# A change to a kernel

A Trainium2 kernel in Tile. Each change is traced through the code before it is run; then its result is given, and at the end why.

## The inputs

From the reference program:

~~~python
D_MODEL = 2048
BATCH = 1
SEQ = 256
DEPTH = 1
CHUNK = 64
NORM_EPS = 1e-6
GDN_HEADS = 8
GDN_HEAD_DIM = 128
GDN_WIDTH = GDN_HEADS * GDN_HEAD_DIM
GDN_CONV = 4
ATT_HEADS = 8
ATT_HEAD_DIM = 128
ATT_WIDTH = ATT_HEADS * ATT_HEAD_DIM
ATT_LEFT_CHUNKS = 8
BAND = (ATT_LEFT_CHUNKS + 1) * CHUNK
REL_MAX = 256
REL_SIZE = REL_MAX + CHUNK
D_FF = 5504
IN_SPLIT = (GDN_WIDTH, GDN_WIDTH, GDN_WIDTH, GDN_WIDTH, GDN_HEADS, GDN_HEADS,
            ATT_WIDTH, ATT_WIDTH, ATT_WIDTH, D_MODEL, D_MODEL)
IN_WIDTH = sum(IN_SPLIT)
kernel_name = "hybrid_gdn_chunkattn_macaron_block"
_drawn_inputs = setup_inputs
def setup_inputs(seed: int = 0) -> dict:
    key = jax.random.key(seed)
    ks = jax.random.split(key, 24)
    f32 = jnp.float32
    L = DEPTH
    nrm = lambda k, shape, fan_in: jax.random.normal(k, shape, f32) * (fan_in ** -0.5)
    gain = lambda k, shape: 1.0 + 0.02 * jax.random.normal(k, shape, f32)
    dt = jnp.exp(jax.random.uniform(ks[8], (L, GDN_HEADS), f32, math.log(1e-3), math.log(1e-1)))
    return {
        "x": jax.random.normal(ks[0], (BATCH, SEQ, D_MODEL), f32),
        "ffn1_norm": gain(ks[1], (L, D_MODEL)),
        "ffn1_w_gate": nrm(ks[2], (L, D_MODEL, D_FF), D_MODEL),
        "ffn1_w_up": nrm(ks[3], (L, D_MODEL, D_FF), D_MODEL),
        "ffn1_w_down": nrm(ks[4], (L, D_FF, D_MODEL), D_FF),
        "mix_norm": gain(ks[5], (L, D_MODEL)),
        "w_in": nrm(ks[6], (L, D_MODEL, IN_WIDTH), D_MODEL),
        "gdn_conv": nrm(ks[7], (L, GDN_CONV, 3 * GDN_WIDTH), GDN_CONV),
        "gdn_A_log": jnp.log(jax.random.uniform(ks[9], (L, GDN_HEADS), f32, 1.0, 16.0)),
        "gdn_dt_bias": dt + jnp.log(-jnp.expm1(-dt)),
        "gdn_out_norm": gain(ks[10], (L, GDN_HEAD_DIM)),
        "att_q_norm": gain(ks[11], (L, ATT_HEAD_DIM)),
        "att_k_norm": gain(ks[12], (L, ATT_HEAD_DIM)),
        "att_rel_bias": 0.1 * jax.random.normal(ks[13], (L, ATT_HEADS, REL_SIZE), f32),
        "w_branch_gdn": nrm(ks[14], (L, GDN_WIDTH, D_MODEL), GDN_WIDTH),
        "w_branch_att": nrm(ks[15], (L, ATT_WIDTH, D_MODEL), ATT_WIDTH),
        "w_out": nrm(ks[16], (L, D_MODEL, D_MODEL), D_MODEL),
        "ffn2_norm": gain(ks[17], (L, D_MODEL)),
        "ffn2_w_gate": nrm(ks[18], (L, D_MODEL, D_FF), D_MODEL),
        "ffn2_w_up": nrm(ks[19], (L, D_MODEL, D_FF), D_MODEL),
        "ffn2_w_down": nrm(ks[20], (L, D_FF, D_MODEL), D_FF),
    }
def setup_inputs(seed=0):
    import zlib
    import numpy as np
    out = dict(_drawn_inputs(seed))
    spreads = {}
    factors = {'ffn1_norm': 5.903,
     'mix_norm': 5.132,
     'gdn_out_norm': 8.0,
     'att_q_norm': 8.0,
     'att_k_norm': 8.0,
     'att_rel_bias': 29.238,
     'ffn2_norm': 22.304}
    for name, (base, spread) in spreads.items():
        noise = np.random.default_rng([zlib.crc32(name.encode()), seed]).standard_normal(out[name].shape)
        drawn = base * np.exp(spread * noise) if base else spread * noise
        out[name] = __import__('jax').numpy.asarray(drawn.astype(out[name].dtype))
    for name, factor in factors.items():
        out[name] = (out[name] * factor).astype(out[name].dtype)
    return out
~~~

## The kernel

This version passes the check below.

~~~python
import math
from contextlib import ExitStack
from itertools import chain
import numpy as np
import concourse.bass as bass
import concourse.tile as tile
from concourse import mybir
from concourse._compat import with_exitstack
F32 = mybir.dt.float32
F32R = mybir.dt.float32r
AF = mybir.ActivationFunctionType
ALU = mybir.AluOpType
AX = mybir.AxisListType
P = 128
T = 256
D = 2048
KD = D // P
FF = 5504
KF = FF // P
H = 8
W = H * P
EPS = 1e-6
BIG = 1e30
NB = 18
B32 = 32
ZG = (352, 352, 336)
@with_exitstack
def block_kernel(ctx: ExitStack, tc: tile.TileContext, a: dict, out: bass.AP):
    nc = tc.nc
    PS = bass.MemoryType.PSUM
    cp = ctx.enter_context(tc.tile_pool(name="const", bufs=1))
    hp = ctx.enter_context(tc.tile_pool(name="heap", bufs=NB))
    wp = ctx.enter_context(tc.tile_pool(name="wts", bufs=3))
    tp = ctx.enter_context(tc.tile_pool(name="tmp", bufs=2))
    sp = ctx.enter_context(tc.tile_pool(name="small", bufs=1))
    accp = ctx.enter_context(tc.tile_pool(name="acc", bufs=4, space=PS))
    corep = ctx.enter_context(tc.tile_pool(name="core", bufs=4, space=PS))
    def heap(shape, dt, name):
        return hp.tile(shape, dt, tag="h", name=name)
    def acc_bank(name):
        return accp.tile([P, 512], F32, tag="acc", name=name)
    def core_bank(name):
        return corep.tile([P, 512], F32, tag="core", name=name)
    def f32(ap):
        return ap.bitcast(F32)
    x_blk = []
    for b in range(2):
        t = heap([P, 8, T], F32, f"x{b}")
        for q in range(2):
            nc.sync.dma_start(t[:, 4 * q : 4 * q + 4, :], a["x"][:, 8 * b + 4 * q : 8 * b + 4 * q + 4, :])
        x_blk.append(t)
    def x(k):
        return x_blk[k // 8][:, k % 8, :]
    vec = cp.tile([P, a["vec"].shape[1]], F32, name="vec")
    nc.scalar.dma_start(vec, a["vec"])
    cst = cp.tile([P, 6, P], F32, name="cst")
    nc.scalar.dma_start(cst, a["cst"])
    ident, upper, lower, m_lo, m_up, ones = (cst[:, i, :] for i in range(6))
    hd = cp.tile([P, 2, H], F32, name="hd")
    nc.scalar.dma_start(hd, a["hd"].partition_broadcast(P))
    vcol = lambda i: vec[:, i : i + 1]
    V_N = (0, KD, 2 * KD)
    V_CONV = 3 * KD
    V_QN, V_KN, V_ON = (V_CONV + 96 + i for i in range(3))
    def rsqrt(dst, v, n, nm):
        s = tp.tile([P, T], F32, name=f"rs_s{nm}", tag="su", bufs=4)[:, :n]
        r = tp.tile([P, T], F32, name=f"rs_r{nm}", tag="su", bufs=4)[:, :n]
        nc.scalar.activation(s, v, AF.Sqrt)
        nc.vector.reciprocal(r, s)
        nc.vector.tensor_mul(s, r, r)
        nc.vector.tensor_mul(s, s, v)
        nc.vector.tensor_scalar(s, s, -0.5, 1.5, op0=ALU.mult, op1=ALU.add)
        nc.vector.tensor_mul(dst, r, s)
    class Xr:
        def __init__(self, nm, wi):
            self.nm, self.wi = nm, wi
            self.blk = []
            self.acc = sp.tile([P, T], F32, name=f"ssq{nm}", tag="ssq", bufs=1)
        def add(self, k):
            if k % 4 == 0:
                self.blk.append(heap([P, 4, 2, T], F32R, f"xr{self.nm}_{k}"))
            b = self.blk[-1][:, k % 4]
            w = vcol(V_N[self.wi] + k)
            nc.scalar.activation(b[:, 0, :], x(k), AF.Copy, scale=w)
            nc.vector.scalar_tensor_tensor(
                b[:, 1, :], x(k), w, f32(b[:, 0, :]), op0=ALU.mult, op1=ALU.subtract
            )
        def square(self, k):
            if k == 0:
                nc.gpsimd.tensor_mul(self.acc, x(k), x(k))
            else:
                sq = tp.tile([P, T], F32, name=f"sq{self.nm}_{k}", tag="sq")
                nc.gpsimd.tensor_mul(sq, x(k), x(k))
                nc.gpsimd.tensor_add(self.acc, self.acc, sq)
        def finish(self):
            ps = core_bank(f"nps{self.nm}")
            nc.tensor.matmul(ps[:, 0:T], ones, self.acc, start=True, stop=True)
            v = tp.tile([P, T], F32, name=f"nv{self.nm}", tag="su", bufs=4)
            nc.vector.tensor_scalar(v, ps[:, 0:T], 1.0 / D, EPS, op0=ALU.mult, op1=ALU.add)
            self.rb = sp.tile([P, T], F32, name=f"rb{self.nm}", tag="rb", bufs=2)
            rsqrt(self.rb, v, T, f"n{self.nm}")
        def by_token(self):
            ps = core_bank(f"nbs{self.nm}")
            self.rn = sp.tile([P, 2], F32, name=f"rn{self.nm}", tag="rn")
            for t in range(2):
                nc.tensor.transpose(ps[:, t * P : (t + 1) * P], self.rb[:, t * P : (t + 1) * P], ident)
                nc.vector.tensor_copy(self.rn[:, t : t + 1], ps[:, t * P : t * P + 1])
        def mov(self, k):
            return self.blk[k // 4][:, k % 4]
    uid = [0]
    def load_split(src, n):
        uid[0] += 1
        raw = wp.tile([P, 1024], F32, tag="raw", name=f"raw{uid[0]}", bufs=4)
        nc.sync.dma_start(raw[:, :n], src)
        wh = wp.tile([P, 1024], F32R, tag="wh", name=f"wh{uid[0]}")
        wl = wp.tile([P, 1024], F32R, tag="wl", name=f"wl{uid[0]}")
        nc.scalar.copy(wh[:, :n], raw[:, :n])
        nc.vector.tensor_sub(wl[:, :n], raw[:, :n], f32(wh[:, :n]))
        return wh, wl
    def run(gen):
        for _ in gen:
            pass
    def weave(core, fill):
        for n in core:
            for _ in range(n):
                next(fill, None)
    def gemm_t(ps, src, kt, mov):
        run(gemm_steps(ps, src, kt, mov))
    def gemm_steps(ps, src, kt, mov):
        k = 0
        for o in range(0, kt * P, 1024):
            n = min(1024, kt * P - o)
            wh, wl = load_split(src[:, o : o + n], n)
            for j in range(n // P):
                mv = mov(k)
                nc.tensor.matmul(
                    ps, wh[:, j * P : (j + 1) * P], mv.rearrange("p a t -> p (a t)"),
                    start=(k == 0), stop=False, skip_group_check=True,
                )
                nc.tensor.matmul(
                    ps[:, 0:T], wl[:, j * P : (j + 1) * P], mv[:, 0, :],
                    start=False, stop=(k == kt - 1), skip_group_check=True,
                )
                k += 1
            if k < kt:
                yield
    def gemm_n(pss, src, kt, mov, n):
        run(gemm_n_steps(pss, src, kt, mov, n))
    def gemm_n_steps(pss, src, kt, mov, n):
        per = 1024 // n
        k = 0
        for o in range(0, kt, per):
            c = min(per, kt - o)
            wh, wl = load_split(src[:, o * n : (o + c) * n], c * n)
            for j in range(c):
                mv = mov(k)
                whj, wlj = (w[:, j * n : (j + 1) * n] for w in (wh, wl))
                for t in range(2):
                    hi = mv[:, 0, t * P : (t + 1) * P]
                    lo = mv[:, 1, t * P : (t + 1) * P]
                    st, en = k == 0, k == kt - 1
                    nc.tensor.matmul(pss[t][:, :n], hi, whj, start=st, stop=False)
                    nc.tensor.matmul(pss[t][:, :n], hi, wlj, start=False, stop=False)
                    nc.tensor.matmul(pss[t][:, :n], lo, whj, start=False, stop=en)
                k += 1
            if k < kt:
                yield
    def gather(ps, nm):
        lo = tp.tile([P, T], F32, name=f"lo{nm}", tag="lo", bufs=3)
        nc.scalar.copy(lo, ps[:, T:])
        s = tp.tile([P, T], F32, name=f"su{nm}", tag="su", bufs=4)
        nc.vector.tensor_add(s, ps[:, 0:T], lo)
        return s
    def split_to(hi, lo, src):
        nc.scalar.copy(hi, src)
        nc.vector.tensor_sub(lo, src, f32(hi))
    def ffn(nm, xr, wg, wu, wd, after):
        hid = []
        for c in range(KF):
            if c % 4 == 0:
                hid.append(heap([P, 4, 2, T], F32R, f"hid{nm}_{c}"))
            pg = acc_bank(f"pg{nm}_{c}")
            gemm_t(pg, wg[c], KD, xr.mov)
            pu = acc_bank(f"pu{nm}_{c}")
            gemm_t(pu, wu[c], KD, xr.mov)
            if c == 0:
                xr.finish()
            g = gather(pg, f"g{nm}_{c}")
            nc.vector.tensor_mul(g, g, xr.rb)
            nc.scalar.activation(g, g, AF.Silu)
            u = gather(pu, f"u{nm}_{c}")
            nc.vector.tensor_mul(u, u, xr.rb)
            nc.vector.tensor_mul(u, u, g)
            hb = hid[-1][:, c % 4]
            split_to(hb[:, 0, :], hb[:, 1, :], u)
        for d in range(KD):
            ps = acc_bank(f"pd{nm}_{d}")
            gemm_t(ps, wd[d], KF, lambda k: hid[k // 4][:, k % 4])
            lo = tp.tile([P, T], F32, name=f"dl{nm}_{d}", tag="lo", bufs=3)
            nc.scalar.activation(lo, ps[:, T:], AF.Copy, scale=0.5)
            nc.vector.scalar_tensor_tensor(x(d), ps[:, 0:T], 0.5, x(d), op0=ALU.mult, op1=ALU.add)
            nc.vector.tensor_add(x(d), x(d), lo)
            if after:
                after.add(d)
                after.square(d)
            else:
                nc.sync.dma_start(out[:, d, :], x(d))
    def attention_project(xr, ab):
        nat = {nm: heap([P, 2, H, P], F32, f"att_{nm}") for nm in "qkv"}
        flat = nat["v"].rearrange("p t h d -> p t (h d)")
        c0 = 0
        for g, n in enumerate(ZG):
            pss = [acc_bank(f"pav{g}{t}") for t in range(2)]
            gemm_n(pss, a["wv"][:, c0 * KD : (c0 + n) * KD], KD, xr.mov, n)
            m = min(n, W - c0)
            for t in range(2):
                sc = xr.rn[:, t : t + 1]
                nc.scalar.activation(flat[:, t, c0 : c0 + m], pss[t][:, :m], AF.Copy, scale=sc)
                if m < n:
                    nc.scalar.activation(
                        ab[:, :, t, :], pss[t][:, m:n].rearrange("p (i h) -> p i h", i=2), AF.Copy, scale=sc
                    )
            c0 += n
        for i, nm in enumerate("qk"):
            for g in range(2):
                pss = [acc_bank(f"pa{nm}{g}{t}") for t in range(2)]
                gemm_n(pss, a["wa"][2 * i + g], KD, xr.mov, 512)
                for t in range(2):
                    nc.scalar.activation(
                        nat[nm][:, t, 4 * g : 4 * g + 4, :], pss[t].rearrange("p (h d) -> p h d", h=4),
                        AF.Copy, scale=xr.rn[:, t : t + 1],
                    )
        return nat
    def attention(nat, ob):
        bias = heap([P, 2, H, P], F32, "att_bias")
        nc.sync.dma_start(bias, a["bias"])
        nc.vector.memset(bias[0:64, 0, :, 64:128], -BIG)
        ss = sp.tile([P, 2, 2, H], F32, name="att_ss")
        for i, nm in enumerate("qk"):
            sqb = heap([P, 2, H, P], F32, f"asq{nm}")
            for t in range(2):
                sq = sqb[:, t]
                nc.scalar.activation(sq, nat[nm][:, t], AF.Square)
                nc.vector.reduce_sum(ss[:, i, t, :], sq, axis=AX.X)
                yield 1
        v = sp.tile([P, 2, 2, H], F32, name="att_v")
        nc.vector.tensor_scalar(v, ss, 1.0 / P, EPS, op0=ALU.mult, op1=ALU.add)
        r = sp.tile([P, 2, 2, H], F32, name="att_r")
        flat = lambda t: t.rearrange("p i t h -> p (i t h)")
        rsqrt(flat(r), flat(v), 32, "att")
        nc.vector.tensor_scalar_mul(r[:, 0], r[:, 0], P**-0.5)
        qk = sp.tile([P, 1], F32, name="att_qk")
        nc.vector.tensor_mul(qk, vcol(V_QN), vcol(V_KN))
        tr = {}
        yield 1
        for i, nm in enumerate("qk"):
            for t in range(2):
                nc.vector.tensor_mul(
                    nat[nm][:, t], nat[nm][:, t], r[:, i, t, :].unsqueeze(2).to_broadcast([P, H, P])
                )
            tr[nm] = heap([P, H, T], F32, f"att_{nm}T")
            for t in range(2):
                for g in range(2):
                    ps = core_bank(f"atr{nm}{t}{g}")
                    for j in range(4):
                        nc.tensor.transpose(ps[:, j * P : (j + 1) * P], nat[nm][:, t, 4 * g + j, :], ident)
                    dst = tr[nm][:, 4 * g : 4 * g + 4, t * P : (t + 1) * P]
                    src = ps.rearrange("p (h d) -> p h d", h=4)
                    if nm == "q":
                        nc.vector.tensor_scalar_mul(dst, src, qk)
                    else:
                        nc.scalar.copy(dst, src)
                    yield 1
        qT, kT, vn = tr["q"], tr["k"], nat["v"]
        scr = heap([P, 4, 4 * P], F32, "att_scr")
        it = 0
        for t in range(2):
            nk = (t + 1) * P
            hn = 4 // (t + 1)
            for h0 in range(0, H, hn):
                tag = f"{t}_{h0}"
                ps = core_bank(f"as{tag}")
                psv = ps.rearrange("p (h k) -> p h k", h=hn)
                for j in range(hn):
                    nc.tensor.matmul(
                        psv[:, j, :], qT[:, h0 + j, t * P : (t + 1) * P], kT[:, h0 + j, 0:nk], start=True, stop=True
                    )
                s = scr[:, it % 2].rearrange("p (h k) -> p h k", h=hn)
                ptT = scr[:, 2 + it % 2].rearrange("p (h a k) -> p h a k", h=hn, k=P)
                it += 1
                if t == 0:
                    nc.vector.tensor_add(s, psv, bias[:, 0, h0 : h0 + hn, :])
                else:
                    for j in range(2):
                        nc.vector.tensor_add(
                            s[:, :, j * P : (j + 1) * P], psv[:, :, j * P : (j + 1) * P], bias[:, 1 - j, h0 : h0 + hn, :]
                        )
                mx = sp.tile([P, hn], F32, name=f"mx{tag}", tag="mx", bufs=3)
                nc.vector.tensor_reduce(mx, s, axis=AX.X, op=ALU.max, negate=True)
                den = sp.tile([P, hn], F32, name=f"den{tag}", tag="den", bufs=3)
                for j in range(hn):
                    nc.scalar.activation(
                        s[:, j, :], s[:, j, :], AF.Exp, bias=mx[:, j : j + 1], accum_out=den[:, j : j + 1]
                    )
                nc.vector.reciprocal(den, den)
                for j in range(hn):
                    nc.vector.tensor_scalar_mul(s[:, j, :], s[:, j, :], den[:, j : j + 1])
                yield 1
                pt = core_bank(f"apt{tag}")
                sv = s.rearrange("p h (a k) -> p (h a) k", k=P)
                for j in range(4):
                    nc.tensor.transpose(pt[:, j * P : (j + 1) * P], sv[:, j, :], ident)
                nc.scalar.copy(scr[:, 2 + (it - 1) % 2], pt)
                yield 1
                po = core_bank(f"ao{tag}")
                for j in range(hn):
                    for b in range(t + 1):
                        nc.tensor.matmul(
                            po[:, j * P : (j + 1) * P], vn[:, b, h0 + j, :], ptT[:, j, b, :],
                            start=(b == 0), stop=(b == t),
                        )
                dst = ob[h0 // 4][:, h0 % 4 : h0 % 4 + hn, :, t * P : (t + 1) * P]
                src = po[:, 0 : hn * P].rearrange("p (h k) -> p h k", h=hn)
                split_to(dst[:, :, 0, :], dst[:, :, 1, :], src)
    def gdn_project(xr, blk):
        for i, nm in enumerate("qkv"):
            blk[nm] = heap([P, H, T], F32, f"gdn_{nm}")
            for h in range(H):
                ct = 8 * i + h
                ps = acc_bank(f"pc{ct}")
                yield from gemm_steps(ps, a["wc"][ct], KD, xr.mov)
                s = gather(ps, f"c{ct}")
                nc.vector.tensor_mul(s, s, xr.rb)
                y = tp.tile([P, T], F32, name=f"cy{ct}", tag="sq")
                cw = lambda j: vcol(V_CONV + 4 * ct + j)
                nc.scalar.activation(y, s, AF.Copy, scale=cw(3))
                for j in range(1, 4):
                    nc.vector.scalar_tensor_tensor(
                        y[:, j:], s[:, : T - j], cw(3 - j), y[:, j:], op0=ALU.mult, op1=ALU.add
                    )
                nc.scalar.activation(blk[nm][:, h, :], y, AF.Silu)
                yield
    def gdn_core(blk, ab, res):
        QT, KT, VT = blk["q"], blk["k"], blk["v"]
        S16 = [P, 2, H]
        def small(nm):
            return sp.tile(S16, F32, name=f"gs_{nm}")
        u = small("u")
        for t in range(2):
            nc.vector.tensor_add(u[:, t], ab[:, 0, t], hd[:, 1])
        e, den, s1, s2, pl = (small(n) for n in ("e", "den", "s1", "s2", "pl"))
        nc.scalar.activation(e, u, AF.Abs)
        nc.scalar.activation(e, e, AF.Exp, scale=-1.0)
        nc.vector.tensor_scalar_add(den, e, 2.0)
        nc.vector.reciprocal(den, den)
        nc.vector.tensor_mul(s1, e, den)
        nc.vector.tensor_mul(s2, s1, s1)
        nc.vector.tensor_scalar(pl, s2, 2.0 / 17, 2.0 / 15, op0=ALU.mult, op1=ALU.add)
        for c in (13, 11, 9, 7, 5, 3, 1):
            nc.vector.tensor_mul(pl, pl, s2)
            nc.vector.tensor_scalar_add(pl, pl, 2.0 / c)
        nc.vector.tensor_mul(pl, pl, s1)
        nc.vector.tensor_scalar_max(u, u, 0.0)
        nc.vector.tensor_add(u, u, pl)
        al = sp.tile([P, H], F32, name="gs_al")
        nc.scalar.activation(al, hd[:, 0], AF.Exp)
        g = small("g")
        for t in range(2):
            nc.vector.scalar_tensor_tensor(g[:, t], u[:, t], -1.0, al, op0=ALU.mult, op1=ALU.mult)
        beta = small("beta")
        nc.scalar.activation(beta, ab[:, 1], AF.Exp, scale=-1.0)
        nc.vector.tensor_scalar_add(beta, beta, 1.0)
        nc.vector.reciprocal(beta, beta)
        pG = core_bank("pG")
        for t in range(2):
            nc.tensor.matmul(pG[:, t * H : (t + 1) * H], upper, g[:, t], start=True, stop=True)
        nc.tensor.matmul(pG[:, 2 * H : 3 * H], lower, g[:, 0], start=True, stop=True)
        G = small("G")
        nc.vector.tensor_copy(G.rearrange("p t h -> p (t h)"), pG[:, 0 : 2 * H])
        eL = sp.tile([P, H], F32, name="gs_eL")
        nc.scalar.activation(eL, pG[:, 2 * H : 3 * H], AF.Exp)
        eG = small("eG")
        nc.scalar.activation(eG, G, AF.Exp)
        yield 1
        ss = sp.tile([P, 2, 2, H], F32, name="gdn_ss")
        sqb = heap([P, 4, 4, P], F32, "gdn_sq")
        for i, src in enumerate((KT, QT)):
            for t in range(2):
                for hh in range(2):
                    ps = core_bank(f"psq{i}{t}{hh}")
                    for j in range(4):
                        nc.tensor.transpose(ps[:, j * P : (j + 1) * P], src[:, 4 * hh + j, t * P : (t + 1) * P], ident)
                    sq = sqb[:, 2 * t + hh]
                    nc.scalar.activation(sq, ps.rearrange("p (h d) -> p h d", h=4), AF.Square)
                    nc.vector.reduce_sum(ss[:, i, t, 4 * hh : 4 * hh + 4], sq, axis=AX.X)
                    yield (t + hh) % 2
        qe = small("qe")
        nc.vector.tensor_scalar(qe, ss[:, 1], EPS, P * EPS, op0=ALU.add, op1=ALU.mult)
        kv = small("kv")
        nc.vector.tensor_scalar_add(kv, ss[:, 0], EPS)
        rk = small("rk")
        rsqrt(rk.rearrange("p t h -> p (t h)"), kv.rearrange("p t h -> p (t h)"), 16, "gk")
        brk, nbr2, nbg = (small(n) for n in ("brk", "nbr2", "nbg"))
        nc.vector.tensor_mul(brk, beta, rk)
        nc.vector.scalar_tensor_tensor(nbr2, brk, -1.0, rk, op0=ALU.mult, op1=ALU.mult)
        nc.vector.tensor_mul(nbg, nbr2, eG)
        E1 = heap([P, 2, H, P], F32, "gdn_E1")
        E2 = heap([P, 2, H, P], F32, "gdn_E2")
        for t in range(2):
            for hh in range(2):
                pB = core_bank(f"pB{t}{hh}")
                for j in range(4):
                    h = 4 * hh + j
                    nc.tensor.matmul(
                        pB[:, j * P : (j + 1) * P], g[:, t, h : h + 1].to_broadcast([P, P]), upper, start=True, stop=True
                    )
                for j in range(4):
                    h = 4 * hh + j
                    sl = pB[:, j * P : (j + 1) * P]
                    gc = G[:, t, h : h + 1]
                    nc.vector.scalar_tensor_tensor(E1[:, t, h], sl, gc, m_lo, op0=ALU.subtract, op1=ALU.max)
                    nc.vector.scalar_tensor_tensor(E2[:, t, h], sl, gc, m_up, op0=ALU.subtract, op1=ALU.min)
                yield 1
        for t in range(2):
            nc.scalar.activation(E1[:, t], E1[:, t], AF.Exp, scale=-1.0)
            nc.scalar.activation(E2[:, t], E2[:, t], AF.Exp)
        tk = lambda B, h, t: B[:, h, t * P : (t + 1) * P]
        grp = lambda ps: ps.rearrange("p (h d) -> p h d", h=4)
        units = lambda B: B.rearrange("p t h d -> p (t h) d")
        X = heap([P, 2 * H, P], F32, "gdn_X")
        Tt = heap([P, 2 * H, P], F32, "gdn_T")
        lw = heap([P, 2, B32 * B32], F32, "gdn_lw")
        ls = heap([P, 4, 512], F32, "gdn_ls")
        Xl = ls[:, 0].rearrange("p (c i) -> p c i", i=B32)
        nc.sync.dma_start(Xl, a["xid"])
        nc.gpsimd.memset(X, 0.0)
        nc.gpsimd.memset(Tt, 0.0)
        strips = [slice(b, b + B32) for b in range(0, P, B32)]
        for t in range(2):
            for hh in range(2):
                ps = core_bank(f"pkk{t}{hh}")
                for j in range(4):
                    h = 4 * hh + j
                    nc.tensor.matmul(ps[:, j * P : (j + 1) * P], tk(KT, h, t), tk(KT, h, t), start=True, stop=True)
                for j in range(4):
                    h = 4 * hh + j
                    nc.vector.scalar_tensor_tensor(
                        E1[:, t, h], ps[:, j * P : (j + 1) * P], nbr2[:, t, h : h + 1], E1[:, t, h],
                        op0=ALU.mult, op1=ALU.mult,
                    )
                yield 1
        A = units(E1)
        Dp = lw[:, 0].rearrange("p (j a u) -> p j a u", a=2, u=2 * H)
        L = lw[:, 1].rearrange("p (j i) -> p j i", i=B32)
        for n, b in enumerate(strips):
            src = A[b, :, b].rearrange("p u j -> p j u").unsqueeze(2).to_broadcast([B32, B32, 2, 2 * H])
            if n % 2:
                nc.gpsimd.tensor_copy(Dp[b], src)
            else:
                nc.scalar.copy(Dp[b], src)
        nc.vector.transpose(lw[:, 1], lw[:, 0])
        for j in range(B32 - 1):
            n, m = B32 - 1 - j, min(j + 1, 16)
            p = ls[:, 1, : m * n].rearrange("p (c i) -> p c i", i=n)
            nc.vector.tensor_mul(
                p, L[:, j, j + 1 :].unsqueeze(1).to_broadcast([P, m, n]), Xl[:, :m, j : j + 1].to_broadcast([P, m, n])
            )
            nc.vector.tensor_add(Xl[:, :m, j + 1 :], Xl[:, :m, j + 1 :], p)
            if j % 5 == 4:
                yield 1
        yield 1
        nc.vector.transpose(ls[:, 1], ls[:, 0])
        for n, b in enumerate(strips):
            dst = X[b, :, b].rearrange("p u (a c) -> p u a c", a=2)
            src = ls[b, 1].rearrange("p (c a u) -> p u a c", a=2, u=2 * H)
            if n % 2:
                nc.gpsimd.tensor_copy(dst, src)
            else:
                nc.scalar.copy(dst, src)
        for b in strips:
            nc.vector.transpose(Tt[b, :, b], X[b, :, b])
        yield 1
        Q = ls[:, 2:4].rearrange("p a (u c) -> p (a u) c", c=64)
        def double(nm, right, take):
            for g in range(2):
                ps = core_bank(f"pq{nm}{g}")
                for j in range(8):
                    u = 8 * g + j
                    r = right(Tt[:, u])
                    dst = ps[:, 64 * j : 64 * j + 64]
                    nc.tensor.matmul(
                        dst.rearrange("p (a c) -> p a c", a=2) if len(r.shape) == 3 else dst, A[:, u], r, start=True, stop=True
                    )
                nc.scalar.copy(Q[:, 8 * g : 8 * g + 8], ps.rearrange("p (u c) -> p u c", c=64))
                yield 1
            for g in range(2):
                ps = core_bank(f"pt{nm}{g}")
                for j in range(8):
                    u = 8 * g + j
                    nc.tensor.matmul(ps[:, 64 * j : 64 * j + 64], X[:, u], Q[:, u], start=True, stop=True)
                take(slice(8 * g, 8 * g + 8), ps.rearrange("p (u c) -> p u c", c=64))
                yield 1
        def take32(us, v):
            nc.scalar.copy(Tt[0:32, us, 32:64], v[0:32, :, 0:32])
            nc.vector.tensor_copy(Tt[64:96, us, 96:128], v[64:96, :, 32:64])
        def take64(us, v):
            nc.vector.tensor_copy(Tt[0:64, us, 64:128], v[0:64])
        yield from double(32, lambda t: t.rearrange("p (a b c) -> p a b c", a=2, b=2)[:, :, 1, :], take32)
        for g in range(4):
            ps = core_bank(f"px{g}")
            for j in range(4):
                nc.tensor.transpose(ps[:, j * P : (j + 1) * P], Tt[:, 4 * g + j], ident)
            nc.scalar.copy(X[0:64, 4 * g : 4 * g + 4, 0:64], grp(ps)[0:64, :, 0:64])
            yield g % 2
        yield from double(64, lambda t: t[:, 64:128], take64)
        for t in range(2):
            for hh in range(2):
                hs = slice(4 * hh, 4 * hh + 4)
                ps = core_bank(f"pqk{t}{hh}")
                for j in range(4):
                    h = 4 * hh + j
                    nc.tensor.matmul(ps[:, j * P : (j + 1) * P], tk(KT, h, t), tk(QT, h, t), start=True, stop=True)
                nc.vector.tensor_mul(E2[:, t, hs], grp(ps), E2[:, t, hs])
                pv = core_bank(f"pvt{t}{hh}")
                for j in range(4):
                    nc.tensor.transpose(pv[:, j * P : (j + 1) * P], tk(VT, 4 * hh + j, t), ident)
                for j in range(4):
                    h = 4 * hh + j
                    nc.scalar.activation(tk(VT, h, t), pv[:, j * P : (j + 1) * P], AF.Copy, scale=brk[:, t, h : h + 1])
                if t == 0:
                    pk = core_bank(f"pkt{hh}")
                    for j in range(4):
                        nc.tensor.transpose(pk[:, j * P : (j + 1) * P], tk(KT, 4 * hh + j, t), ident)
                    for j in range(4):
                        h = 4 * hh + j
                        nc.scalar.activation(tk(KT, h, 0), pk[:, j * P : (j + 1) * P], AF.Copy, scale=eL[:, h : h + 1])
                yield 1
        S = QT[:, :, 0:P]
        kd = KT[:, :, 0:P]
        o = E2
        for t in range(2):
            for hh in range(2):
                hs = slice(4 * hh, 4 * hh + 4)
                if t == 1:
                    p1 = core_bank(f"pks{hh}")
                    for j in range(4):
                        h = 4 * hh + j
                        nc.tensor.matmul(p1[:, j * P : (j + 1) * P], tk(KT, h, 1), S[:, h], start=True, stop=True)
                    for j in range(4):
                        h = 4 * hh + j
                        nc.vector.scalar_tensor_tensor(
                            tk(VT, h, 1), p1[:, j * P : (j + 1) * P], nbg[:, 1, h : h + 1], tk(VT, h, 1),
                            op0=ALU.mult, op1=ALU.add,
                        )
                    yield 1
                p2 = core_bank(f"py{t}{hh}")
                for j in range(4):
                    h = 4 * hh + j
                    nc.tensor.matmul(p2[:, j * P : (j + 1) * P], Tt[:, H * t + h], tk(VT, h, t), start=True, stop=True)
                nc.scalar.copy(VT[:, hs, t * P : (t + 1) * P], grp(p2))
                yield 1
                if t == 0:
                    p3 = core_bank(f"psS{hh}")
                    for j in range(4):
                        h = 4 * hh + j
                        nc.tensor.matmul(p3[:, j * P : (j + 1) * P], kd[:, h], tk(VT, h, 0), start=True, stop=True)
                    nc.scalar.copy(S[:, hs], grp(p3))
                p4 = core_bank(f"po{t}{hh}")
                for j in range(4):
                    h = 4 * hh + j
                    nc.tensor.matmul(p4[:, j * P : (j + 1) * P], E2[:, t, h], tk(VT, h, t), start=True, stop=True)
                if t == 0:
                    nc.vector.tensor_copy(o[:, 0, hs], grp(p4))
                else:
                    p5 = core_bank(f"pqs{hh}")
                    for j in range(4):
                        h = 4 * hh + j
                        nc.tensor.matmul(p5[:, j * P : (j + 1) * P], tk(QT, h, 1), S[:, h], start=True, stop=True)
                    for j in range(4):
                        h = 4 * hh + j
                        nc.scalar.activation(
                            o[:, 1, h], p5[:, j * P : (j + 1) * P], AF.Copy, scale=eG[:, 1, h : h + 1]
                        )
                    nc.vector.tensor_add(o[:, 1, hs], grp(p4), o[:, 1, hs])
                yield 1
        so = small("so")
        sqb = heap([P, 2, H, P], F32, "gdn_osq")
        for t in range(2):
            sq = sqb[:, t]
            nc.scalar.activation(sq, o[:, t], AF.Square)
            nc.vector.reduce_sum(so[:, t], sq, axis=AX.X)
        nc.vector.scalar_tensor_tensor(so, so, 1.0 / P, qe, op0=ALU.mult, op1=ALU.add)
        ro = small("ro")
        rsqrt(ro.rearrange("p t h -> p (t h)"), so.rearrange("p t h -> p (t h)"), 16, "go")
        res[:] = o, ro
    def z_project(xr, res):
        z = heap([P, 2, H, P], F32, "gdn_z")
        res.append(z)
        for g in range(2):
            pss = [acc_bank(f"pz{g}{t}") for t in range(2)]
            yield from gemm_n_steps(pss, a["wa"][4 + g], KD, xr.mov, 512)
            for t in range(2):
                nc.scalar.activation(
                    z[:, t, 4 * g : 4 * g + 4, :], pss[t].rearrange("p (h d) -> p h d", h=4),
                    AF.Silu, scale=xr.rn[:, t : t + 1],
                )
            yield
    def gdn_out(o, ro, z, oa):
        for t in range(2):
            for hh in range(2):
                for j in range(4):
                    h = 4 * hh + j
                    nc.vector.scalar_tensor_tensor(
                        o[:, t, h], o[:, t, h], ro[:, t, h : h + 1], z[:, t, h], op0=ALU.mult, op1=ALU.mult
                    )
                ps = core_bank(f"pot{t}{hh}")
                for j in range(4):
                    nc.tensor.transpose(ps[:, j * P : (j + 1) * P], o[:, t, 4 * hh + j], ident)
                src = ps.rearrange("p (h k) -> p h k", h=4)
                dst = oa[hh][:, :, :, t * P : (t + 1) * P]
                nc.scalar.activation(dst[:, :, 0, :], src, AF.Copy, scale=vcol(V_ON))
                nc.vector.scalar_tensor_tensor(
                    dst[:, :, 1, :], src, vcol(V_ON), f32(dst[:, :, 0, :]), op0=ALU.mult, op1=ALU.subtract
                )
                yield 1
    xr1 = Xr("1", 0)
    for k in range(KD):
        xr1.add(k)
    for k in range(KD):
        xr1.square(k)
    xr2 = Xr("2", 1)
    ffn("1", xr1, a["wg1"], a["wu1"], a["wd1"], xr2)
    xr2.finish()
    xr2.by_token()
    ob = [heap([P, 4, 2, T], F32R, f"ob{i}") for i in range(2)]
    ab = sp.tile([P, 2, 2, H], F32, name="gdn_ab")
    nat = attention_project(xr2, ab)
    blk = {}
    fill = gdn_project(xr2, blk)
    weave(attention(nat, ob), fill)
    run(fill)
    gates = []
    def branch_att():
        for d in range(KD):
            if d % 8 == 0:
                gates.append(heap([P, 8, T], F32, f"gate1{d}"))
            ps = acc_bank(f"pwb{d}")
            yield from gemm_steps(ps, a["wbr"][KD + d], H, lambda k: ob[k // 4][:, k % 4])
            lo = tp.tile([P, T], F32, name=f"wbl{d}", tag="lo", bufs=3)
            nc.scalar.copy(lo, ps[:, T:])
            nc.vector.tensor_add(gates[d // 8][:, d % 8, :], ps[:, 0:T], lo)
            yield
    def gate(i):
        for d in range(KD):
            if i == 0 and d % 8 == 0:
                gates.append(heap([P, 8, T], F32, f"gate0{d}"))
            ps = acc_bank(f"pgt{i}{d}")
            yield from gemm_steps(ps, a["wgt"][KD * i + d], KD, xr2.mov)
            s = gather(ps, f"gt{i}{d}")
            nc.vector.tensor_mul(s, s, xr2.rb)
            if i == 0:
                nc.scalar.activation(gates[2 + d // 8][:, d % 8, :], s, AF.Sigmoid)
            else:
                nc.scalar.activation(s, s, AF.Sigmoid)
                gd = gates[d // 8][:, d % 8, :]
                nc.vector.tensor_mul(gd, gd, s)
            yield
    zl, res = [], []
    fill = chain(branch_att(), z_project(xr2, zl), gate(1), gate(0))
    weave(gdn_core(blk, ab, res), fill)
    while not zl:
        next(fill)
    oa = [heap([P, 4, 2, T], F32R, f"oa{i}") for i in range(2)]
    weave(gdn_out(*res, zl[0], oa), fill)
    run(fill)
    mg = []
    for d in range(KD):
        if d % 4 == 0:
            mg.append(heap([P, 4, 2, T], F32R, f"mg{d}"))
        ps = acc_bank(f"pwa{d}")
        gemm_t(ps, a["wbr"][d], H, lambda k: oa[k // 4][:, k % 4])
        s = gather(ps, f"wa{d}")
        nc.vector.tensor_mul(s, s, gates[2 + d // 8][:, d % 8, :])
        nc.vector.tensor_add(s, s, gates[d // 8][:, d % 8, :])
        mb = mg[-1][:, d % 4]
        split_to(mb[:, 0, :], mb[:, 1, :], s)
    xr3 = Xr("3", 2)
    for d in range(KD):
        ps = acc_bank(f"pwo{d}")
        gemm_t(ps, a["wo"][d], KD, lambda k: mg[k // 4][:, k % 4])
        lo = tp.tile([P, T], F32, name=f"wol{d}", tag="lo", bufs=3)
        nc.scalar.copy(lo, ps[:, T:])
        nc.vector.tensor_add(x(d), x(d), ps[:, 0:T])
        nc.vector.tensor_add(x(d), x(d), lo)
        xr3.add(d)
        xr3.square(d)
    ffn("3", xr3, a["wg2"], a["wu2"], a["wd2"], None)
_ORDER = ["x", "vec", "cst", "xid", "hd", "bias", "wg1", "wu1", "wd1", "wa", "wv", "wc", "wgt", "wbr", "wo", "wg2", "wu2", "wd2"]
def _tiles_t(w):
    k, c = w.shape
    return np.ascontiguousarray(
        w.reshape(k // P, P, c // P, P).transpose(2, 1, 0, 3).reshape(c // P, P, k)
    )
def _tiles_n(w, n):
    k, c = w.shape
    return np.ascontiguousarray(
        w.reshape(k // P, P, c // n, n).transpose(2, 1, 0, 3).reshape(c // n, P, (k // P) * n)
    )
def _constants():
    i = np.arange(P)
    r, c = i[:, None], i[None, :]
    cst = np.zeros((P, 6, P), np.float32)
    cst[:, 0] = r == c
    cst[:, 1] = r <= c
    cst[:, 2] = r > c
    cst[:, 3] = np.where(c < r, 0.0, BIG)
    cst[:, 4] = np.where(r <= c, 0.0, -BIG)
    cst[:, 5] = 1.0
    xid = np.zeros((P, B32 // 2, B32), np.float32)
    c, i = np.arange(B32 // 2)[None, :, None], np.arange(B32)[None, None, :]
    xid[:] = i == r[:, :, None] % B32 // 16 * 16 + c
    return cst, xid
def _layout(i):
    one = {k: np.asarray(v)[0] for k, v in i.items()}
    cols = lambda v: v.reshape(-1, P).T
    m = {"x": np.ascontiguousarray(one["x"].T.reshape(KD, P, T).transpose(1, 0, 2))}
    conv = one["gdn_conv"].reshape(4, 24, P).transpose(2, 1, 0).reshape(P, 96)
    m["vec"] = np.ascontiguousarray(np.concatenate(
        [cols(one["ffn1_norm"]), cols(one["mix_norm"]), cols(one["ffn2_norm"]), conv,
         cols(one["att_q_norm"]), cols(one["att_k_norm"]), cols(one["gdn_out_norm"])], axis=1))
    m["cst"], m["xid"] = _constants()
    m["hd"] = np.ascontiguousarray(np.stack([one["gdn_A_log"], one["gdn_dt_bias"]]))
    q, k = np.arange(P)[:, None], np.arange(P)[None, :]
    rb = one["att_rel_bias"]
    m["bias"] = np.ascontiguousarray(
        np.stack([rb[:, q - k + 63 + P * j] if j else rb[:, np.maximum(q - k + 63, 0)] for j in range(2)]).transpose(2, 0, 1, 3))
    w = one["w_in"]
    s = np.cumsum([0, W, W, W, W, H, H, W, W, W, D, D])
    part = lambda j: w[:, s[j] : s[j + 1]]
    m["wa"] = np.concatenate([_tiles_n(part(j), 512) for j in (6, 7, 3)])
    v = np.concatenate([part(8), part(4), part(5)], axis=1)
    c = np.cumsum((0,) + ZG)
    m["wv"] = np.concatenate([_tiles_n(v[:, c[g] : c[g + 1]], n)[0] for g, n in enumerate(ZG)], axis=1)
    m["wc"] = _tiles_t(w[:, : s[3]])
    m["wgt"] = _tiles_t(w[:, s[9] :])
    m["wbr"] = np.concatenate([_tiles_t(one["w_branch_gdn"]), _tiles_t(one["w_branch_att"])])
    m["wo"] = _tiles_t(one["w_out"])
    for f, n in (("ffn1", "1"), ("ffn2", "2")):
        m["wg" + n] = _tiles_t(one[f + "_w_gate"])
        m["wu" + n] = _tiles_t(one[f + "_w_up"])
        m["wd" + n] = _tiles_t(one[f + "_w_down"])
    return m
def kernel(**inputs):
    import concourse.bacc as bacc
    from concourse.bass_utils import run_bass_kernel_spmd
    m = _layout(inputs)
    nc = bacc.Bacc("TRN2", target_bir_lowering=False, num_devices=1)
    args = {}
    for name in _ORDER:
        args[name] = nc.dram_tensor(name, m[name].shape, mybir.dt.from_np(m[name].dtype), kind="ExternalInput").ap()
    out = nc.dram_tensor("y", (P, KD, T), F32, kind="ExternalOutput").ap()
    with tile.TileContext(nc) as tc:
        block_kernel(tc, args, out)
    r = run_bass_kernel_spmd(nc, [{n: m[n] for n in _ORDER}], core_ids=[0])
    y = r.results[0]["y"]
    return np.ascontiguousarray(y.transpose(1, 0, 2).reshape(D, T).T)[None]
~~~

## The check

Each version is built for the chip and then run in the instruction-level simulator with its race detector on. The run must end, and the outputs must be finite and agree with the reference within bounds. A version can fail by a data race, a semaphore race, a deadlock, NaN or inf, wrong values, a read of memory that it has not written, or a refusal by the build. The simulator fills memory that was never written with NaN and refuses most reads of bytes that still belong to an earlier tile. Tile gives a tile its slot at its first write; tiles of one tag take their slots in the order in which the code first writes them, while other ready work may be reordered; a deadlock over slots is found when the kernel is built.

## Change 1, to the kernel above

~~~diff
--- before.py
+++ after.py
@@ -666,7 +666,7 @@
                 nc.vector.tensor_mul(gd, gd, s)
             yield
     zl, res = [], []
-    fill = chain(branch_att(), z_project(xr2, zl), gate(1), gate(0))
+    fill = chain(branch_att(), gate(1), z_project(xr2, zl), gate(0))
     weave(gdn_core(blk, ab, res), fill)
     while not zl:
         next(fill)
~~~

### Trace

1. The diff has one hunk. It changes the order inside `chain(...)`: `gate(1)` now runs ahead of `z_project(xr2, zl)`. It touches when `z` (heap tag "h", 8 KiB of the 18 slots) is created and written, when `zl` fills, the order of "acc" banks and of raw/wh/wl loads, and when `gates[0..1]` are multiplied. No shape or operand changes.

2. Steps per generator. `branch_att`: kt=8 gives one 1024 chunk, no inner yield, so one step per d, 16 in all. `gate(i)`: kt=16 gives two chunks, one inner yield plus the outer one, so 2 per d, 32 in all. `z_project`: per=1024//512=2, 8 chunks, 7 inner yields plus one outer, so 8 per g, 16 in all. Old ranges: branch 1-16, z 17-32, gate(1) 33-64, gate(0) 65-96. New ranges: branch 1-16, gate(1) 17-48, z 49-64, gate(0) 65-96.

3. Steps that `gdn_core` hands out. After eG: 1. Square loop, `yield (t + hh) % 2`: 0,1,1,0 twice, total 5. E1/E2: 9. pkk: 13. Solve, j=4,9,14,19,24,29: 19, then 20. After the Tt transposes: 21. First `double`: 25. px, `yield g % 2`: 27. Second `double`: 31. pqk: 35. State loop: t=0 gives 4, t=1 gives 6: 45. The weave therefore ends with fill at step 45.

4. Does `gate(1)` use gates before they exist? It reads `gates[d // 8]`, first at step 18. `branch_att` appended both tiles at steps 1 and 9 and wrote d=15 at step 16. The multiply follows those writes in program order, so this move is sound.

5. Does `gate(0)` still index properly? `gates[2 + d // 8]` needs two earlier entries, and `gate(1)` appends none because of `i == 0 and d % 8 == 0`. The list order stays gate10, gate18, gate00, gate08.

6. Heap slots. Before step 16: x 2, xr2 4, ob 2, blk 3, gates 2, E1, E2, ls, X, Tt make 18. `lw`, first written after 13 steps, is a nineteenth and must await an ob tile. The remaining branch work (d up to 15) needs no new heap tile and does not depend on `lw`, so ob can be released. After that 17 are live, and now without z, which previously made 18. Pressure during the core is lower, and no cycle over slots appears there.

7. Is z ready for `gdn_out`? The guard is `while not zl: next(fill)`. Fill stands at 45, so the loop makes steps 46, 47 and 48, the last yield of `gate(1)`. Step 49 enters `z_project`, which runs `z = heap(...)` and `res.append(z)`, then `gemm_n_steps` for its first two k values, and yields. `zl` is now non-empty and the loop stops. Only the tile() call has been made; nothing has written z.

8. First write of z: the `AF.Silu` activation after all 8 chunks of g=0. Chunk 1 is step 49 and chunk 8 is step 56, so z heads 0-3 are written in step 56 and heads 4-7 in step 64.

9. First read of z: `gdn_out` at t=0, hh=0, j=0 runs `scalar_tensor_tensor(o[:, t, h], o[:, t, h], ro..., z[:, t, h], ...)` before its first yield, with fill at 49. Its four yields advance fill to 50, 51, 52 and 53. The last group (t=1, hh=1) is traced at fill 52. All 16 reads of z thus come before step 56.

10. Can scheduling repair this? Dependencies come from traced order: a read traced before any write has no producer to wait for, and the later Silu writes are ordered behind those reads. In the old order z finished at step 32, well before 45, so the guard never had to do more than pass. Here the read names a tile without a slot at its first use, or bytes nobody wrote for it.

11. Other readers: `oa` would be computed from that z and feed `mg` and the output, so NaN or wrong values would only be downstream. The `xr2.rn` scale and acc pairs are unchanged.

12. Weighing: the read of z before its first write is certain on every schedule. Slots and gates show no earlier fault. How the builder treats a read of a tile with no slot is not printed; an unwritten read is the direct description. The forecast is a failure by reading z before anything has written it.

Verdict before the run: it reads memory that it has not written, or goes out of bounds (chance of passing: 2 in 100).

### Result

The version read memory that it had not written, or went out of bounds.

~~~text
RuntimeError: Attempt to read data for sbuf tensor gdn_z_11280 (id: 1701) accessed memory that's potentially conflicting with
  - gdn_ls_9854 (line 39, id: 1539)
~~~

## Trying a fix

Step 9 of the trace found this fault: `gdn_out` reads `gdn_z` (id 1701) before its first write. The message's second tensor, `gdn_ls` (id 1539), is a core tile of heap tag "h", so the unwritten z names bytes that conflict with it. The guard must stand for written data, not for the tile() call.

~~~diff
--- before.py
+++ after.py
@@ -596,5 +596,4 @@
     def z_project(xr, res):
         z = heap([P, 2, H, P], F32, "gdn_z")
-        res.append(z)
         for g in range(2):
             pss = [acc_bank(f"pz{g}{t}") for t in range(2)]
@@ -606,4 +605,5 @@
                 )
             yield
+        res.append(z)
     def gdn_out(o, ro, z, oa):
         for t in range(2):
~~~

With the append after both groups, the guard runs through step 64, and step 65 fills `zl` and enters `gate(0)`. All Silu writes then precede the z reads. The new order lets `gate(0)` start before `oa`; then x 2, xr2 4, gates 4, E2, osq, z and oa 2 make 15 heap tiles, below 18. `gate(0)` still follows, so `next(fill)` cannot run dry. Some risk remains in slots during the core. Chance of passing: 94 in 100.

The patched version passed the check.

The run confirms that z is written before `gdn_out` reads it; the patched version was not run on a chip. The patch cures the fault and keeps the reordered chain. No sound interleaving is lost with the order of change 1, since that order put every read of z ahead of its writes. Steps 46 to 65 now stand in the guard, between `gdn_core` and `gdn_out` in the code, and `gdn_out` starts with fill at 65. Appending before the last `yield`, once both groups are written, would let the guard stop at 64 (not run).

## Why change 1 failed

The deciding rule comes from the check's text and the message: the simulator refuses most reads of bytes that still belong to an earlier tile, the read of z by `scalar_tensor_tensor` here included. The order comes from the code. Before the change the length of the core's weave protected these reads, because both Silu writes lay inside it; the guard added nothing. A chip would be harmed too (not run): the code puts the reads before the writes, so the gate would multiply by leftover bytes.

The trace in hindsight. The forecast before the first run was right. Steps 7 to 9 decided it, and their counts, with the 45 of step 3, hold on recount.

One side claim is false. Step 6 says z "previously made 18". In written order z was first written at old step 24, after the solve's last read of `lw` before step 20, so 16 tiles plus z make 17. Nothing rests on it.

Steps 10 and 12 left open how a tile with no earlier write is treated. The result settles it: the build went through, and the simulator refused the read.

To carry over. When generators in a chain are reordered, check what a readiness flag really marks: if it is set when a tile is created, count the steps to the tile's writes and compare them with its first read.
